# A change to a kernel

A Trainium2 kernel in raw Bass. Each change is traced through the code before it is run; then its result is given, and at the end why.

## The inputs

From the reference program:

~~~python
D_MODEL = 1024
BATCH = 1
SEQ = 256
DEPTH = 1
HEAD_DIM = 64
ROPE_THETA = 10000.0
NORM_EPS = 1e-6
NEG_INF = -1e30
NSA_HEADS = 8
NSA_KV_HEADS = 2
NSA_GROUP = NSA_HEADS // NSA_KV_HEADS
CMP_BLOCK = 32
CMP_STRIDE = 16
SLC_BLOCK = 64
SLC_TOPN = 16
WINDOW = 512
SLC_QBLOCK = 64
WIN_QBLOCK = 128
DSA_HEADS = 8
DSA_KV_RANK = 128
IDX_HEADS = 8
IDX_DIM = 64
DSA_TOPK = 256
DSA_QBLOCK = 128
PEER_HEADS = 8
PEER_KEYS = 128
PEER_EXPERTS = PEER_KEYS * PEER_KEYS
PEER_KEY_DIM = 128
PEER_HALF = PEER_KEY_DIM // 2
PEER_TOPK = 16
PEER_CHUNK = 128
NSA_Q_DIM = NSA_HEADS * HEAD_DIM
NSA_KV_DIM = NSA_KV_HEADS * HEAD_DIM
DSA_Q_DIM = DSA_HEADS * HEAD_DIM
IDX_Q_DIM = IDX_HEADS * IDX_DIM
IN_SPLITS = (NSA_Q_DIM, NSA_KV_DIM, NSA_KV_DIM, NSA_KV_DIM, NSA_KV_DIM, NSA_KV_DIM, NSA_KV_DIM,
             3 * NSA_HEADS, DSA_Q_DIM, DSA_KV_RANK, IDX_Q_DIM, IDX_DIM, IDX_HEADS, 2 * D_MODEL)
D_IN = sum(IN_SPLITS)
kernel_name = "hybrid_nsa_dsa_peer_adaln_block"
def setup_inputs(seed: int = 0) -> dict:
    key = jax.random.key(seed)
    ks = jax.random.split(key, 24)
    L, D = DEPTH, D_MODEL
    nrm = lambda k, shape, std: jax.random.normal(k, shape, jnp.float32) * std
    gain = lambda k, shape: 1.0 + 0.05 * jax.random.normal(k, shape, jnp.float32)
    return {
        "x": nrm(ks[0], (BATCH, SEQ, D), 1.0),
        "c": nrm(ks[1], (BATCH, D), 1.0),
        "ada_w": nrm(ks[2], (L, D, 6 * D), 0.5 * D ** -0.5),
        "ada_b": nrm(ks[3], (L, 6 * D), 0.01),
        "norm1_g": gain(ks[4], (L, D)),
        "w_in": nrm(ks[5], (L, D, D_IN), D ** -0.5),
        "cmp_pos": nrm(ks[6], (L, CMP_BLOCK, HEAD_DIM), 0.1),
        "cmp_w1_k": nrm(ks[7], (L, CMP_BLOCK, HEAD_DIM, HEAD_DIM), (CMP_BLOCK * HEAD_DIM) ** -0.5),
        "cmp_w2_k": nrm(ks[8], (L, HEAD_DIM, HEAD_DIM), HEAD_DIM ** -0.5),
        "cmp_w1_v": nrm(ks[9], (L, CMP_BLOCK, HEAD_DIM, HEAD_DIM), (CMP_BLOCK * HEAD_DIM) ** -0.5),
        "cmp_w2_v": nrm(ks[10], (L, HEAD_DIM, HEAD_DIM), HEAD_DIM ** -0.5),
        "kv_norm_g": gain(ks[11], (L, DSA_KV_RANK)),
        "w_uk": nrm(ks[12], (L, DSA_KV_RANK, HEAD_DIM), DSA_KV_RANK ** -0.5),
        "w_uv": nrm(ks[13], (L, DSA_KV_RANK, HEAD_DIM), DSA_KV_RANK ** -0.5),
        "w_br_nsa": nrm(ks[14], (L, NSA_Q_DIM, D), NSA_Q_DIM ** -0.5),
        "w_br_dsa": nrm(ks[15], (L, DSA_Q_DIM, D), DSA_Q_DIM ** -0.5),
        "w_out": nrm(ks[16], (L, D, D), D ** -0.5),
        "norm2_g": gain(ks[17], (L, D)),
        "peer_wq": nrm(ks[18], (L, D, PEER_HEADS * PEER_KEY_DIM), D ** -0.5),
        "peer_subkeys": nrm(ks[19], (L, PEER_HEADS, 2, PEER_KEYS, PEER_HALF), PEER_HALF ** -0.5),
        "peer_u": nrm(ks[20], (L, PEER_EXPERTS, D), D ** -0.5),
        "peer_v": nrm(ks[21], (L, PEER_EXPERTS, D), 0.5),
        "final_g": gain(ks[22], (D,)),
    }
def setup_inputs(seed=0):
    import zlib
    import numpy as np
    out = dict(_drawn_inputs(seed))
    spreads = {}
    factors = {'ada_b': 4.758,
     'norm1_g': 4.893,
     'cmp_pos': 7.117,
     'cmp_w1_k': 3.693,
     'cmp_w2_k': 3.697,
     'kv_norm_g': 8.0,
     'norm2_g': 3.009}
    for name, (base, spread) in spreads.items():
        noise = np.random.default_rng([zlib.crc32(name.encode()), seed]).standard_normal(out[name].shape)
        drawn = base * np.exp(spread * noise) if base else spread * noise
        out[name] = jnp.asarray(drawn.astype(out[name].dtype))
    for name, factor in factors.items():
        out[name] = (out[name] * factor).astype(out[name].dtype)
    return out
~~~

## The kernel

This version passes the check below. Parts that the changes do not touch are left out, as marked.

~~~python
from contextlib import ExitStack
import concourse.bass as bass
import numpy as np
from concourse import mybir
F32 = mybir.dt.float32
F32R = mybir.dt.float32r
I32 = mybir.dt.int32
U32 = mybir.dt.uint32
ALU = mybir.AluOpType
ACT = mybir.ActivationFunctionType
AX = mybir.AxisListType
P = 128
D = 1024
KT = D // P
T = 256
TT = T // P
DH = 64
HALF = DH // 2
HEADS = 8
# ... lines 20 to 22 left out
CMP_LEN, CMP_STEP = 32, 16
NCMP = T // CMP_STEP - 1
TOPK_DSA = min(256, T // 4)
KEYS = 128
TOPK = 16
SPLITS = (512, 128, 128, 128, 128, 128, 128, 24, 512, 128, 512, 64, 8, 2048)
NAMES = ("q_n", "kc", "vc", "ks", "vs", "kw", "vw", "g_n", "q_d", "ckv", "qi", "ki", "wi", "g_m")
CHUNKS = (("qi",), ("kc", "ks", "kw", "ki", "g_n", "wi"), ("ckv", "vc", "vs", "vw"), ("q_d",), ("q_n",))
START = dict(zip(NAMES, np.cumsum((0,) + SPLITS[:-1]).tolist()))
SIZE = dict(zip(NAMES, SPLITS))
CHUNK_COLS = [sum(SIZE[n] for n in c) for c in CHUNKS]
# ... lines 34 to 57 left out
WSLOTS = 6
# ... lines 59 to 62 left out
SLOT_OF = [POST_SLOT[c] if c in POST_SLOT else n % WSLOTS for n, c in enumerate(LOADS)]
USE_OF = [SLOT_OF[:n].count(SLOT_OF[n]) for n in range(len(LOADS))]
# ... lines 65 to 82 stand in the diff
        jobs.append(("ckv", tt))
    for tt in range(TT):
        jobs.append(("kdvd", tt))
    for r in (4, 5, 6, 7, 8, 9):
# ... lines 87 to 92 stand in the diff
EACH = len(UNITS) // TT
UNIT_GATE = [4 + u if u < EACH else None for u in range(len(UNITS))]
# ... lines 95 to 108 left out
ON_DVE = [v for v in range(FIRST_STEPS) if v % SHARE == SHARE // 2]
# ... lines 110 to 116 stand in the diff
LAST = (STEPS - 2, STEPS - 1)
EARLY_STEPS = 2
FIRST_HALF = STEPS // TT
def build(nc, A, out):
    with ExitStack() as ctx:
        def sb(name, cols, parts=P, dt=F32):
            return ctx.enter_context(nc.sbuf_tensor(name, [parts, cols], dt))
        def sem(name):
            return ctx.enter_context(nc.semaphore(name))
        arena = sb("arena", KEYS * T)
# ... lines 127 to 148 left out
        ident = table("ident")
        x3 = xT[:, :].rearrange("p (k t) -> p k t", k=KT)
        def tiles(t, k):
            return t.rearrange("p (k t) -> p k t", k=k)
        wslot = [t[:, s * WCOLS:(s + 1) * WCOLS] for t in (arena, extra) for s in range(WSLOTS // 2)]
        at = WSLOTS // 2 * WCOLS
# ... lines 155 to 161 stand in the diff
        g2diag = arena[:, at:at + D]
        h2row = [extra[:, 11 * D:12 * D], arena[:, at + 3 * D:at + 4 * D]]
        x1row = [arena[:, at + (4 + tt) * D:at + (5 + tt) * D] for tt in range(TT)]
        sq1 = tiles(arena[:, at + 8 * T:at + 16 * T], KT)
        ada_sum = [arena[:, at + 16 * T + i * 512:at + 16 * T + (i + 1) * 512] for i in range(4)]
# ... lines 167 to 174 stand in the diff
        at += 16 * T
        ckvT = arena[:, at:at + T]
        kdv = arena[:, at + T:at + 2 * T].rearrange("p (a n) -> p a n", a=TT)
        at += 2 * T
        scr = arena[:, at:]
        zv = scr[:, 0:1024].rearrange("p (a n) -> p a n", a=TT)
        zk = scr[:, 1024:1088].rearrange("p (a n) -> p a n", a=TT)
        rope_a = scr[:, 1088:1600]
        rope_b = scr[:, 1600:2112]
# ... lines 184 to 201 stand in the diff
        pcT = [rope_b[:, 256 + i * 128:256 + (i + 1) * 128] for i in range(2)]
        otmp = rq[0]
# ... lines 204 to 217 left out
        at = 96 + 2 * NCAND
# ... lines 219 to 245 left out
        ssb = [ring[:, i * 512:(i + 1) * 512] for i in range(2)]
        pT = [ring[:, 1024 + i * 512:1024 + (i + 1) * 512] for i in range(2)]
        o_nsa = [ring[:, 3072 + i * 512:3072 + (i + 1) * 512] for i in range(2)]
        o_dsa = [rope_a, rope_b]
        BB = [ctx.enter_context(nc.psum_tensor(f"banks{i}", [P, 1024], F32)) for i in range(4)]
        B = [BB[i // 2][:, (i % 2) * 512:(i % 2 + 1) * 512] for i in range(8)]
# ... lines 252 to 260 stand in the diff
        w_in = [sem(f"w_in{s}") for s in range(WSLOTS)]
# ... lines 262 to 269 left out
        roped, job_done, job_out = sem("roped"), sem("job_done"), sem("job_out")
        ck_sum, ck_root, ck_ready = sem("ck_sum"), sem("ck_root"), sem("ck_ready")
        gexp = sem("gexp")
        logit_done, relu_done, relu_used = sem("logit_done"), sem("relu_done"), sem("relu_used")
        blk_ready, hid_done, hid_in, tanh_done = sem("blk_ready"), sem("hid_done"), sem("hid_in"), sem("tanh_done")
        hid_ready, cmpkv_done, cmpkv_ready = sem("hid_ready"), sem("cmpkv_done"), sem("cmpkv_ready")
        cs_done, cs_in, cexp_done, pc_ready = sem("cs_done"), sem("cs_in"), sem("cexp_done"), sem("pc_ready")
        pct_done, pct_ready, oc_done, oc_read = sem("pct_done"), sem("pct_ready"), sem("oc_done"), sem("oc_read")
        vbd_ready = sem("vbd_ready")
        ada_in = [sem(f"ada_in{m}") for m in range(4)]
        s_done, s_masked, p_ready, pt_done = sem("s_done"), sem("s_masked"), sem("p_ready"), sem("pt_done")
        pt_ready, o_unit, o_read = sem("pt_ready"), sem("o_unit"), sem("o_read")
        fill_done, fill_out = sem("fill_done"), sem("fill_out")
        o_ready, ot_done, ot_ready = sem("o_ready"), sem("ot_done"), sem("ot_ready")
# ... lines 284 to 292 left out
        g2_ready = sem("g2_ready")
# ... lines 294 to 311 left out
        def _(sp):
            sp.dma_start(par[:, :], A["par"]).then_inc(par_in, 16)
            sp.dma_start(x3, A["x"].rearrange("(k p) t -> p k t", p=P)).then_inc(x_in, 16)
            for n, (kind, m) in enumerate(LOADS):
# ... lines 316 to 319 left out
                if kind == "win":
                    at = KT * CHUNK_AT[m]
                    dst, src = slot[:, 0:KT * CHUNK_COLS[m]], A["w_in"][:, at:at + KT * CHUNK_COLS[m]]
                else:
                    dst, src = slot, A["w_" + kind][m]
                if kind == "ada" and m < 4:
                    half = WCOLS // 2
                    sp.dma_start(dst[:, 0:half], src[:, 0:half]).then_inc(ada_in[m], 16)
                    dst, src = dst[:, half:], src[:, half:]
# ... lines 329 to 341 left out
            for n in range(TT + 1):
                sp.wait_ge(y_ready, n + 1)
                tt, half = (0, slice(0, D)) if n == 0 else (1, slice((n - 1) * 512, n * 512))
# ... lines 345 to 347 left out
        def _(pe):
# ... lines 349 to 389 left out
            def job(n):
                kind, *what = JOBS[n]
                bank = B[4 + n % 3]
# ... lines 393 to 403 stand in the diff
                    nc.tensor.transpose(bank[:, 0:P], zv[:, tt, 0:P], ident)
                    for g in range(2):
                        last = nc.tensor.transpose(bank[0:DH, (1 + g) * P:(2 + g) * P],
                                                   zv[:, tt, P + g * DH:P + (g + 1) * DH], ident)
                else:
                    tt, = what
                    pe.wait_ge(job_out, n - 1)
                    last = nc.tensor.matmul(bank[:, 0:2 * DH], ckvT[:, tt * P:(tt + 1) * P], wukv, start=True, stop=True)
                last.then_inc(job_done, 1)
            def gate(m):
                w = chunk(pe, "gate", m // 4).rearrange("p (k n) -> p k n", k=KT)
                if m:
                    pe.wait_ge(fill_out, m)
# ... lines 417 to 433 left out
                project_part(1, tt, 4)
# ... lines 435 to 452 stand in the diff
            pe.wait_ge(w1_in, 32)
            pe.wait_ge(blk_ready, 1)
            for v, w1 in enumerate((w1k, w1v)):
                for l in range(CMP_LEN // 2):
# ... lines 457 to 479 stand in the diff
                nc.tensor.transpose(pct_bank[tt][0:HEADS * NCMP, 0:P], pc[:, tt, :], ident).then_inc(pct_done, 1)
            def block_output(tt):
                pe.wait_ge(pct_ready, tt + 1)
                pe.wait_ge(vbd_ready, tt + 1)
                nc.tensor.matmul(B[4][:, :], pcT[tt][0:HEADS * NCMP, :], vbd[0:HEADS * NCMP, :],
                                 start=True, stop=True).then_inc(oc_done, 1)
            pe.wait_ge(job_out, len(JOBS))
            pe.wait_ge(z_read, 10 - 2)
# ... lines 488 to 495 stand in the diff
            block_scores(0)
            gate(2)
# ... lines 498 to 515 stand in the diff
                pe.wait_ge(p_ready, u + 1)
# ... lines 517 to 523 left out
            def unit_output(u):
                b, tt, hp = UNITS[u]
                g = u // 4
                pe.wait_ge(pt_ready, u + 1)
                if hp == 0:
                    if g in (0, 4):
                        pe.wait_ge(oc_read, tt + 1)
# ... lines 531 to 537 stand in the diff
                        else:
                            first = (2 + b) * P + (h // 4) * DH
# ... lines 540 to 542 left out
                                                v, start=(s == 0), stop=(s == tt))
# ... lines 544 to 553 stand in the diff
                    return piece(pe, kind, m).rearrange("p (k n) -> p k n", k=KT)
                return chunk(pe, kind, m // 4).rearrange("p (k n) -> p k n", k=KT)[:, :, (m % 4) * P:(m % 4 + 1) * P]
            def branch(tt, m):
# ... lines 557 to 560 left out
                pe.wait_ge(ot_ready, 2 * (tt + 1))
# ... lines 562 to 602 left out
            def rows(dst, src, tt):
# ... lines 604 to 606 left out
            def value_step(v):
# ... lines 608 to 612 left out
                for half in range(2):
# ... lines 614 to 616 left out
                    if v == STEPS - 1 and half == 0:
                        last.then_inc(first_half_done, 1)
# ... lines 619 to 625 stand in the diff
                    gate(UNIT_GATE[u])
                if 0 <= u - 1 < EACH:
# ... lines 628 to 638 stand in the diff
                mix_out(0, m)
# ... lines 640 to 645 left out
            for m in range(1, KT + 1):
# ... lines 647 to 652 left out
                if m == 3:
                    rows(BB[3], h2, 0).then_inc(h2row_done, 1)
# ... lines 655 to 663 stand in the diff
                    unit_output(UNIT_AT[g - 2 * BEHIND - 2])
# ... lines 665 to 705 left out
        def _(pool):
# ... lines 707 to 738 left out
        def _(act):
            steps = [0]
            def link(ins):
                steps[0] += 1
                ins.then_inc(act_step, 1)
                act.wait_ge(act_step, steps[0])
# ... lines 745 to 764 left out
            nc.scalar.activation(rstd[:, :], B[0][:, 0:T], ACT.Sqrt, bias=eps[:, 0:1], scale=1.0 / D).then_inc(root_ready, 1)
# ... lines 766 to 776 left out
            def job_copy(n):
                kind, *what = JOBS[n]
# ... lines 779 to 816 stand in the diff
                act.wait_ge(fill_done, m + 1)
                for tt in range(TT):
                    last = nc.scalar.activation(gates[tt][:, m, :], B[6 if m else 3][:, tt * P:(tt + 1) * P], ACT.Copy)
                last.then_inc(fill_out, 1)
            act.wait_ge(hid_done, 1)
            gate_copy(0)
            def logit_copy(q):
                ns = (q // 4 + 1) * P
# ... lines 825 to 831 stand in the diff
            def block_copy(tt):
                act.wait_ge(pct_done, tt + 1)
                nc.scalar.activation(pcT[tt][0:HEADS * NCMP, :], pct_bank[tt][0:HEADS * NCMP, 0:P], ACT.Copy).then_inc(pct_ready, 1)
# ... lines 835 to 841 left out
            def unit_exp(u):
                ns = (UNITS[u][1] + 1) * P
                act.wait_ge(s_masked, u + 1)
# ... lines 845 to 849 left out
            def unit_pt(u):
# ... lines 851 to 854 left out
                nc.scalar.activation(pT[u % 2][:, 0:n], B[2 + u % 2][:, 0:n], ACT.Copy).then_inc(pt_ready, 1)
# ... lines 856 to 862 stand in the diff
# ... lines 863 to 866 left out
            def root2(tt):
                act.wait_ge(ssq2_ready, tt + 1)
                nc.scalar.activation(rstd[:, tt * P:(tt + 1) * P], B[2][:, 0:P], ACT.Sqrt, bias=eps[:, 0:1],
                                     scale=1.0 / D).then_inc(root2_ready, 1)
# ... lines 871 to 882 left out
            def h2row_copy(tt):
                act.wait_ge(h2row_done, tt + 1)
                nc.scalar.activation(h2row[tt], (BB[3], BB[0])[tt][:, :], ACT.Copy).then_inc(h2row_out, 1)
# ... lines 886 to 889 left out
            for u in range(EACH + 1):
# ... lines 891 to 894 left out
                if u < EACH:
# ... lines 896 to 906 stand in the diff
# ... lines 907 to 910 left out
            def diagonal(v):
# ... lines 912 to 915 left out
                if v in DVE_NO:
                    nc.scalar.activation(amount[:, v:v + 1], gel[:, v:v + 1], ACT.Copy, scale=weight[:, v:v + 1]).then_inc(amount_ready, 1)
# ... lines 918 to 945 left out
            for g in range(STEPS):
# ... lines 947 to 978 left out
                if g == AT_G2ROW - 1:
                    act.wait_ge(g2_ready, 1)
                    for k in range(KT):
                        nc.scalar.activation(g2diag[:, k * P:(k + 1) * P], ident, ACT.Identity,
                                             scale=mod[:, 5 * KT + k:5 * KT + k + 1]).then_inc(g2diag_ready, 1)
# ... lines 984 to 986 left out
                if g == AT_G2ROW + 3:
                    for k in range(KT):
                        nc.scalar.activation(g2diag[:, k * P:(k + 1) * P], ident, ACT.Identity,
                                             scale=param("gf")[:, k:k + 1]).then_inc(gfdiag_ready, 1)
# ... lines 991 to 1003 left out
        def _(dve):
            steps = [0]
            V = nc.vector
            def link(ins):
                steps[0] += 1
                ins.then_inc(dve_step, 1)
                dve.wait_ge(dve_step, steps[0])
# ... lines 1011 to 1073 left out
            def rope(r):
                c, tt = ROPES[r]
# ... lines 1076 to 1082 stand in the diff
                    dve.wait_ge(z_done, 2 * pos + tt + 1)
                    src = B[(2 * pos + tt) % 4][:, 0:cols]
# ... lines 1085 to 1090 left out
                if r:
                    dve.wait_ge(roped, r)
# ... lines 1093 to 1097 left out
                else:
                    last.then_inc(z_read, 1)
                    read[0] += 1
# ... lines 1101 to 1107 stand in the diff
                rope(r)
# ... lines 1109 to 1113 left out
            for tt in range(TT):
                dve.wait_ge(zv_ready, tt + 1)
                dve.wait_ge(*((ck_sum, tt) if tt else (roped, 4)))
                V.tensor_tensor_reduce(out=rope_a[:, 0:P], in0=zv[:, tt, 0:P], in1=zv[:, tt, 0:P], scale=1.0, scalar=0.0,
                                       op0=ALU.mult, op1=ALU.add, accum_out=small[:, tt:tt + 1]).then_inc(ck_sum, 1)
# ... lines 1119 to 1121 left out
                V.tensor_scalar(zv[:, tt, 0:P], zv[:, tt, 0:P], small[:, 4 + tt:5 + tt], None, ALU.mult).then_inc(ck_ready, 1)
# ... lines 1123 to 1135 stand in the diff
                        last = V.tensor_tensor(dst, src, pos.unsqueeze(1).unsqueeze(1).to_broadcast([DH, 2, NCMP, lh]), ALU.add)
# ... lines 1137 to 1145 left out
            V.tensor_tensor(hid[:, 120:180], hid[:, 60:120], x, ALU.mult).then_inc(hid_in, 1)
# ... lines 1147 to 1149 left out
            V.tensor_copy(hidrep.rearrange("p (g r n) -> p g r n", g=2, r=4),
                          hid[:, 330:360].rearrange("p (g n) -> p g n", g=2).unsqueeze(2).to_broadcast([DH, 2, 4, NCMP])).then_inc(hid_ready, 1)
# ... lines 1152 to 1156 left out
            def score_add(q):
                tt, hp = divmod(q, 4)
# ... lines 1159 to 1165 stand in the diff
                        dve.wait_ge(relu_done, q + 1)
# ... lines 1167 to 1170 left out
                    else:
                        V.scalar_tensor_tensor(sc, r, wh, sc, ALU.mult, ALU.add).then_inc(relu_used, 1)
# ... lines 1173 to 1175 left out
            rows = HEADS * NCMP
            def block_values():
                V.tensor_tensor(vbd[0:rows, :].rearrange("p (h f) -> p h f", h=HEADS),
                                vcmp[0:rows, :].unsqueeze(1).to_broadcast([rows, HEADS, DH]),
                                table("bmask")[0:rows, :].unsqueeze(2).to_broadcast([rows, HEADS, DH]), ALU.mult).then_inc(vbd_ready, 1)
            def block_max(tt):
# ... lines 1182 to 1188 stand in the diff
                dve.wait_ge(cexp_done, tt + 1)
# ... lines 1190 to 1195 left out
                V.tensor_tensor(s, s, csum[:, 0:8].unsqueeze(2).to_broadcast([P, HEADS, NCMP]), ALU.mult).then_inc(pc_ready, 1)
# ... lines 1197 to 1201 left out
                dve.wait_ge(oc_read, tt + 1)
# ... lines 1203 to 1209 stand in the diff
            block_norm(0)
            block_sum(0)
            def finish(g):
# ... lines 1213 to 1219 stand in the diff
                    V.tensor_tensor(o_dsa[tt].rearrange("p (h f) -> p h f", h=HEADS), o,
                                    r.unsqueeze(2).to_broadcast([P, HEADS, DH]), ALU.mult).then_inc(o_read, 1)
                    dve.wait_ge(o_read, g + 1)
                else:
                    link(V.tensor_tensor(r, r, gate3[:, tt, :, BRANCHES[b][3]], ALU.mult))
                    V.tensor_tensor(otmp.rearrange("p (h f) -> p h f", h=HEADS), o,
                                    r.unsqueeze(2).to_broadcast([P, HEADS, DH]), ALU.mult).then_inc(o_read, 1)
                    dve.wait_ge(o_read, g + 1)
                    link(V.tensor_tensor(o_nsa[tt], o_nsa[tt], otmp, ALU.add))
            def unit_mask(u):
                b, tt, hp = UNITS[u]
                ns = (tt + 1) * P
                dve.wait_ge(s_done, u + 1)
                if u >= 2:
                    dve.wait_ge(pt_done, u - 1)
                if u == 0:
# ... lines 1236 to 1242 stand in the diff
                V.tensor_scalar(negmax[:, 2 * (u % 2):2 * (u % 2) + 2], rowmax[:, 2 * (u % 2):2 * (u % 2) + 2], -1.0, None,
                                ALU.mult).then_inc(s_masked, 1)
# ... lines 1245 to 1252 left out
            def heads_done(tt):
                dve.wait_ge(o_read, 3 * (tt + 1))
                V.tensor_copy(small[:, 8:9], small[:, 4:5]).then_inc(o_ready, 1)
# ... lines 1256 to 1264 left out
            def residual(tt, m):
                dve.wait_ge(mo_done, KT * tt + m + 1)
                x = x3[:, m, tt * P:(tt + 1) * P]
                V.scalar_tensor_tensor(x, B[m % 2][:, 0:P], mod[:, 2 * KT + m:2 * KT + m + 1], x, ALU.mult, ALU.add).then_inc(x1_ready, 1)
# ... lines 1269 to 1275 left out
            for u in range(EACH):
# ... lines 1277 to 1279 left out
                for m, k in UNIT_ADA[u]:
# ... lines 1281 to 1293 stand in the diff
            for i in range(4):
# ... lines 1295 to 1525 left out
def first_pieces():
    cols = np.arange(6 * D)
    cols[0:2 * D] = cols[0:2 * D].reshape(2, 4, 2 * P).transpose(1, 0, 2).reshape(-1)
    return cols
def late_pieces(ada_w, w_br, w_out, peer_wq):
    def tiles(w, rows, cols):
        return w[rows, cols].reshape(-1, P, cols.stop - cols.start).transpose(1, 0, 2).reshape(P, D)
# ... lines 1533 to 1537 left out
    return np.stack([source[kind](m, j) for kind, m, j in LATE])
def kernel(**inputs):
# ... lines 1540 to 1544 left out
    def tiles(w):
        return w.reshape(-1, P, w.shape[1]).transpose(1, 0, 2).reshape(P, -1)
# ... lines 1547 to 1552 stand in the diff
        "par": par,
# ... lines 1554 to 1566 stand in the diff
        "subkeys": a["peer_subkeys"][0].transpose(1, 3, 0, 2).reshape(P, HEADS * KEYS),
        "uv": np.concatenate([a["peer_u"][0], a["peer_v"][0]], 1),
# ... lines 1569 to 1580 left out
~~~

## The check

Each version is built for the chip and then run in the instruction-level simulator with its race detector on. The run must end, and the outputs must be finite and agree with the reference within bounds. A version can fail by a data race, a semaphore race, a deadlock, NaN or inf, wrong values, a read of memory that it has not written, or a refusal by the build. The simulator fills memory that was never written with NaN and refuses most reads of bytes that still belong to an earlier tile.

## Change 1, to the kernel above

~~~diff
--- before.py
+++ after.py
@@ -65,18 +65,23 @@
 BEFORE = [max((i for i in range(n) if SLOT_OF[i] == SLOT_OF[n]), default=None) for n in range(len(LOADS))]
 CHUNK_NO = {c: n for n, c in enumerate(LOADS)}
 WCOLS = KT * 512
-QI, QD, QN = 0, 8, 16
-KC, KS, KW, KI, VC, KD = 0, 2, 4, 6, 7, 9
+PAIRS = HEADS // 2
+QI, QD, QN = 0, PAIRS, 2 * PAIRS
+KS, KW, KI, KD = 0, 1, 2, 3
+KC, VC = 0, 2
 ROPES = [(0, 0), (0, 1), (1, 0), (1, 1), (3, 0), (3, 1), ("kd", 0), ("kd", 1), (4, 0), (4, 1)]
 ROPE_HEADS = {0: 8, 1: 7, 3: 8, 4: 8, "kd": 1}
 def transpose_jobs():
     jobs = []
     def heads(r):
         c, tt = ROPES[r]
-        dst, first = {0: ("q", QI), 3: ("q", QD), 4: ("q", QN), 1: ("k", KC), "kd": ("k", KD)}[c]
-        n = ROPE_HEADS[c]
-        for h in range(0, n, 4):
-            jobs.append(("rope", r, h, min(4, n - h), dst, first + h, tt))
+        if c == 1:
+            jobs.append(("rope", r, "c", 0, 2, tt))
+            jobs.append(("rope", r, "k", KS, 3, tt))
+        elif c == "kd":
+            jobs.append(("rope", r, "k", KD, 1, tt))
+        else:
+            jobs.append(("rope", r, "q", {0: QI, 3: QD, 4: QN}[c], PAIRS, tt))
     for r in (0, 1, 2, 3):
         heads(r)
     for tt in range(TT):
@@ -87,6 +92,9 @@
         heads(r)
     return jobs
 JOBS = transpose_jobs()
+CKV_JOB = min(j for j, w in enumerate(JOBS) if w[0] == "ckv")
+KDVD_JOB = min(j for j, w in enumerate(JOBS) if w[0] == "kdvd")
+QN_JOB = min(j for j, w in enumerate(JOBS) if w[0] == "rope" and w[1] == 8)
 BRANCHES = (("slc", QN, KS, 1), ("win", QN, KW, 2), ("dsa", QD, KD, None))
 UNITS = [(b, tt, hp) for tt in range(TT) for b in range(3) for hp in range(HEADS // 2)]
 GROUPS = len(UNITS) // 4
@@ -110,7 +118,7 @@
 ON_PE = [v for v in range(STEPS) if v not in ON_DVE and v != STEPS - 2]
 PE_NO = {v: i for i, v in enumerate(ON_PE)}
 DVE_NO = {v: i for i, v in enumerate(ON_DVE)}
-UNIT_AT = {7 + 3 * i: EACH + i for i in range(EACH)}
+UNIT_AT = {8 + 3 * i: EACH + i for i in range(EACH)}
 AT_OT, AT_BR, AT_OUT, AT_SSQ, AT_WQ, AT_H2ROW = 52, 56, 74, 93, 99, 118
 AT_BLK, AT_X1ROW, AT_G2ROW, AT_OUT0 = 7, 122, 133, 148
 BEHIND = 3
@@ -155,7 +163,7 @@
         hT = tiles(arena[:, at:at + KT * T], KT)
         at += KT * T
         q_at = at
-        q_tile = [tiles(arena[0:DH, at + tt * 24 * P:at + (tt + 1) * 24 * P], 24) for tt in range(TT)]
+        q_tile = [tiles(arena[:, at + tt * 3 * D:at + tt * 3 * D + 3 * PAIRS * P], 3 * PAIRS) for tt in range(TT)]
         oT = tiles(arena[:, at:at + D], KT).rearrange("p (b k) t -> p b k t", b=2)
         q2T = tiles(arena[:, at + D:at + 2 * D], KT)
         sq2 = tiles(arena[:, at + 2 * D:at + 3 * D], KT)
@@ -167,8 +175,9 @@
         at += 24 * T
         g2row = arena[:, at:at + D]
         gfrow = arena[:, at + D:at + 2 * D]
-        kT = tiles(arena[0:DH, at:at + 10 * T], 10)
-        at += 10 * T
+        kT = tiles(arena[:, at:at + 4 * T], 4)
+        kvc = tiles(arena[0:DH, at + 4 * T:at + 8 * T], 4)
+        at += 8 * T
         blk = arena[:, at:at + CMP_LEN * 2 * NCMP].rearrange("p (v l n) -> p v l n", v=2, l=CMP_LEN // 2)
         gates = [tiles(arena[:, at + tt * 16 * P:at + (tt + 1) * 16 * P], 16) for tt in range(TT)]
         sub = [arena[:, at + tt * 2048:at + (tt + 1) * 2048].rearrange("p (s n) -> p s n", n=KEYS) for tt in range(TT)]
@@ -184,18 +193,18 @@
         rq = [scr[:, 2112 + i * 512:2112 + (i + 1) * 512] for i in range(2)]
         hid = scr[0:DH, 3136:3496]
         hidrep = scr[0:DH, 3496:3616]
-        kcmpT = scr[0:DH, 5084:5114]
+        kcmpT = scr[:, 5084:5114]
         csum = best8
         score = scr[:, 3660:4172].rearrange("p (a n) -> p a n", a=TT)
         work = scr[:, 4172:4684].rearrange("p (a n) -> p a n", a=TT)
         wukv = scr[:, 4684:4812]
         vcmp = wukv[:, 0:DH]
-        w2kv = scr[0:DH, 4812:4940]
+        w2kv = scr[0:DH, 5114:5306]
         posT = scr[0:DH, 4940:4972]
         ssig = scr[:, 4972:4972 + TT * 24]
         wis = scr[:, 5020:5020 + TT * HEADS]
         rowsum = scr[:, 5036:5036 + GROUPS * HEADS]
-        assert at + 5114 <= KEYS * T
+        assert at + 5306 <= KEYS * T
         relu = [rope_a, rope_b]
         vbd = rope_a
         pc = rope_b[:, 0:240].rearrange("p (a n) -> p a n", a=TT)
@@ -252,9 +261,10 @@
         acc = [BB[3], BB[2]]
         score_bank = [[BB[1], BB[2]], [BB[1], BB[2]]]
         merge_bank = [[B[4], B[5]], [B[2], B[3]]]
+        turn_bank = [[B[6], B[7]], [B[0], B[1]]]
         o_bank = [B[4], B[5], B[4], B[5], B[4], B[5]]
-        logit_bank = [B[0], B[1], B[2], B[3], B[2], B[3], B[2], B[3]]
-        cs_bank, pct_bank = [B[0], B[4]], [B[2], B[4]]
+        logit_bank = [BB[q % 2] for q in range(4)] + [BB[1 - q % 2] for q in range(4)]
+        cs_bank, pct_bank = [BB[0], BB[2]], [B[2], B[4]]
         logit_relu = [relu[0], relu[1], relu[0], relu[1], ssb[0], ssb[1], ssb[0], ssb[1]]
         par_in, x_in, tab_in, sk_in = sem("par_in"), sem("x_in"), sem("tab_in"), sem("sk_in")
         w1_in, w2_in, out_done = sem("w1_in"), sem("w2_in"), sem("out_done")
@@ -393,11 +403,14 @@
                 if n >= 3:
                     pe.wait_ge(job_out, n - 2)
                 if kind == "rope":
-                    r, h, count, _, _, _ = what
+                    r, to, first, count, _ = what
                     pe.wait_ge(roped, r + 1)
                     for i in range(count):
-                        last = nc.tensor.transpose(bank[0:DH, i * P:(i + 1) * P],
-                                                   rq[r % 2][:, (h + i) * DH:(h + i + 1) * DH], ident)
+                        if to == "c":
+                            last = nc.tensor.transpose(bank[0:DH, i * P:(i + 1) * P], rq[r % 2][:, i * DH:(i + 1) * DH], ident)
+                        else:
+                            pair = i + (1 if JOBS[n - 1][2:3] == ("c",) else 0)
+                            last = nc.tensor.transpose(bank[:, i * P:(i + 1) * P], rq[r % 2][:, pair * P:(pair + 1) * P], ident)
                 elif kind == "ckv":
                     tt, = what
                     pe.wait_ge(ck_ready, tt + 1)
@@ -435,18 +448,17 @@
             for c in range(2):
                 for tt in range(TT):
                     project_part(c, tt, 6)
-            for n in range(0, 4):
+            for n in range(0, 2):
                 job(n)
             project(2, 2)
-            for n in range(4, 8):
+            for n in range(2, CKV_JOB):
                 job(n)
             project(3, 3)
-            job(8)
-            job(9)
+            for n in range(CKV_JOB, KDVD_JOB):
+                job(n)
             project(4, 4)
             pe.wait_ge(w2_in, 48)
-            first_qn = min(j for j, w in enumerate(JOBS) if w[0] == "rope" and w[1] == 8)
-            for n in range(10, first_qn):
+            for n in range(KDVD_JOB, QN_JOB):
                 job(n)
             pe.wait_ge(z_read, 6)
             gate(0)
@@ -457,23 +469,26 @@
                     last = nc.tensor.matmul(B[7][0:DH, 320 + 64 * v:320 + 64 * v + 2 * NCMP], w1[:, l, :], blk[:, v, l, :],
                                             start=(l == 0), stop=(l == CMP_LEN // 2 - 1))
             last.then_inc(hid_done, 1)
-            for n in range(first_qn, len(JOBS)):
+            for n in range(QN_JOB, len(JOBS)):
                 job(n)
             def logits(q):
                 tt, hp = divmod(q, 4)
                 ns = (tt + 1) * P
-                if q == 3:
+                if q == 1:
                     pe.wait_ge(fill_out, 1)
-                if q >= 6:
+                if q in (2, 3, 6, 7):
                     pe.wait_ge(relu_done, q - 1)
                 for i in range(2):
-                    last = nc.tensor.matmul(logit_bank[q][:, i * ns:(i + 1) * ns], q_tile[tt][:, QI + 2 * hp + i, :],
-                                            kT[:, KI, 0:ns], start=True, stop=True)
+                    rows = slice(i * DH, (i + 1) * DH)
+                    last = nc.tensor.matmul(logit_bank[q][:, i * 512:i * 512 + ns], q_tile[tt][rows, QI + hp, :],
+                                            kT[rows, KI, 0:ns], start=True, stop=True)
                 last.then_inc(logit_done, 1)
             def block_scores(tt):
-                for h in range(HEADS):
-                    last = nc.tensor.matmul(cs_bank[tt][:, h * NCMP:(h + 1) * NCMP], q_tile[tt][:, QN + h, :],
-                                            kcmpT[:, (h // 4) * NCMP:(h // 4 + 1) * NCMP], start=True, stop=True)
+                for hp in range(PAIRS):
+                    for i in range(2):
+                        rows = slice(i * DH, (i + 1) * DH)
+                        last = nc.tensor.matmul(cs_bank[tt][:, i * 512 + hp * NCMP:i * 512 + (hp + 1) * NCMP], q_tile[tt][rows, QN + hp, :],
+                                                kcmpT[rows, i * NCMP:(i + 1) * NCMP], start=True, stop=True)
                 last.then_inc(cs_done, 1)
             def block_turn(tt):
                 pe.wait_ge(pc_ready, tt + 1)
@@ -488,8 +503,8 @@
             for q in range(4):
                 logits(q)
             pe.wait_ge(hid_ready, 1)
-            nc.tensor.matmul(B[7][0:DH, P:P + 2 * NCMP], w2kv[:, 0:DH], hid[:, 300:330], start=True, stop=True)
-            nc.tensor.matmul(B[7][0:HEADS * NCMP, T:T + DH], hidrep, w2kv[:, DH:2 * DH], start=True, stop=True).then_inc(cmpkv_done, 1)
+            nc.tensor.matmul(B[7][:, P:P + 2 * NCMP], w2kv[:, 0:2 * DH], hid[:, 300:330], start=True, stop=True)
+            nc.tensor.matmul(B[7][0:HEADS * NCMP, T:T + DH], hidrep, w2kv[:, 2 * DH:3 * DH], start=True, stop=True).then_inc(cmpkv_done, 1)
             gate(1)
             pe.wait_ge(cmpkv_ready, 1)
             pe.wait_ge(relu_done, 4)
@@ -498,18 +513,19 @@
             block_turn(0)
             gate(3)
             block_output(0)
-            def unit_scores(u):
+            def unit_scores(u, i):
                 b, tt, hp = UNITS[u]
                 ns = (tt + 1) * P
                 _, q0, k0, _ = BRANCHES[b]
-                if u >= 2:
+                if i == 0 and tt == 0 and u >= 1:
+                    pe.wait_ge(s_masked, u)
+                if i == 0 and tt == 1:
                     pe.wait_ge(s_masked, u - 1)
-                for i in range(2):
-                    h = 2 * hp + i
-                    kh = k0 if b == 2 else k0 + h // 4
-                    last = nc.tensor.matmul(B[u % 2][:, i * ns:(i + 1) * ns], q_tile[tt][:, q0 + h, :],
-                                            kT[:, kh, 0:ns], start=True, stop=True)
-                last.then_inc(s_done, 1)
+                rows = slice(i * DH, (i + 1) * DH)
+                dst = B[i][:, 0:ns] if tt == 0 else B[u % 2][:, i * ns:(i + 1) * ns]
+                last = nc.tensor.matmul(dst, q_tile[tt][rows, q0 + hp, :], kT[rows, k0, 0:ns], start=True, stop=True)
+                if i == 1:
+                    last.then_inc(s_done, 1)
             def unit_transposes(u):
                 _, tt, _ = UNITS[u]
                 ns = (tt + 1) * P
@@ -531,7 +547,7 @@
                     if g >= 2:
                         pe.wait_ge(o_read, g - 1)
                 for i in range(2):
-                    h = 2 * hp + i
+                    h = PAIRS * i + hp
                     for s in range(tt + 1):
                         if b == 2:
                             v = kdv[:, s, DH:2 * DH]
@@ -544,10 +560,13 @@
                 last.then_inc(o_unit, 1)
             def turn_outputs(tt):
                 pe.wait_ge(o_ready, tt + 1)
+                if tt == 0:
+                    pe.wait_ge(g2_ready, 1)
+                    pe.wait_ge(fill_out, 16)
                 for b in range(2):
                     src = (o_nsa, o_dsa)[b][tt]
                     for k in range(4):
-                        last = nc.tensor.transpose(B[b][:, k * P:(k + 1) * P], src[:, k * P:(k + 1) * P], ident)
+                        last = nc.tensor.transpose(turn_bank[tt][b][:, k * P:(k + 1) * P], src[:, k * P:(k + 1) * P], ident)
                     last.then_inc(ot_done, 1)
             def columns(kind, tt, m):
                 if tt:
@@ -619,7 +638,8 @@
                 last.then_inc(v_used, 1)
             for u in range(EACH + 2):
                 if u < EACH:
-                    unit_scores(u)
+                    unit_scores(u, 0)
+                    unit_scores(u, 1)
                 if u in ADA_AT:
                     ada(ADA_AT[u])
                 if u < EACH:
@@ -628,11 +648,9 @@
                     unit_transposes(u - 1)
                 if u >= 2:
                     unit_output(u - 2)
-            logits(4)
-            logits(5)
+            for q in range(4, 8):
+                logits(q)
             turn_outputs(0)
-            logits(6)
-            logits(7)
             for m in range(KT):
                 branch(0, m)
             for m in range(KT):
@@ -655,9 +673,12 @@
             pe.wait_ge(sub_ready, HEADS)
             for g in range(STEPS + 1):
                 if g in UNIT_AT:
-                    unit_scores(UNIT_AT[g])
+                    assert g - 1 in PE_NO
+                    unit_scores(UNIT_AT[g], 0)
                 if g - 1 in PE_NO and g - 1 >= EARLY_STEPS:
                     value_step(g - 1)
+                if g in UNIT_AT:
+                    unit_scores(UNIT_AT[g], 1)
                 if g - BEHIND - 2 in UNIT_AT:
                     unit_transposes(UNIT_AT[g - BEHIND - 2])
                 if g - 2 * BEHIND - 2 in UNIT_AT:
@@ -779,38 +800,38 @@
                 bank = B[4 + n % 3]
                 act.wait_ge(job_done, n + 1)
                 if kind == "rope":
-                    r, _, count, to, head, tt = what
-                    dst = q_tile[tt][:, head:head + count, :] if to == "q" else kT[:, head:head + count, tt * P:(tt + 1) * P]
-                    last = nc.scalar.activation(dst, bank[0:DH, 0:count * P].rearrange("p (h t) -> p h t", h=count), ACT.Copy)
+                    r, to, first, count, tt = what
+                    dst = (q_tile[tt][:, first:first + count, :] if to == "q" else
+                           (kT if to == "k" else kvc)[:, first:first + count, tt * P:(tt + 1) * P])
+                    src = bank[0:DH, 0:count * P] if to == "c" else bank[:, 0:count * P]
+                    last = nc.scalar.activation(dst, src.rearrange("p (h t) -> p h t", h=count), ACT.Copy)
                 elif kind == "ckv":
                     tt, = what
-                    nc.scalar.activation(kT[:, VC:VC + 2, tt * P:(tt + 1) * P],
+                    nc.scalar.activation(kvc[:, VC:VC + 2, tt * P:(tt + 1) * P],
                                          bank[0:DH, P:3 * P].rearrange("p (h t) -> p h t", h=2), ACT.Copy)
                     last = nc.scalar.activation(ckvT[:, tt * P:(tt + 1) * P], bank[:, 0:P], ACT.Identity, scale=param("kvg"))
                 else:
                     tt, = what
                     last = nc.scalar.activation(kdv[:, tt, :], bank[:, 0:2 * DH], ACT.Copy)
                 last.then_inc(job_out, 1)
-            for n in range(0, 4):
+            for n in range(0, 2):
                 job_copy(n)
             for tt in range(TT):
                 act.wait_ge(z_done, 4 + tt + 1)
                 nc.scalar.activation(zv[:, tt, :], B[tt][:, :], ACT.Copy).then_inc(zv_ready, 1)
-            for n in range(4, 8):
+            for n in range(2, CKV_JOB):
                 job_copy(n)
             for tt in range(TT):
                 act.wait_ge(ck_sum, tt + 1)
                 nc.scalar.activation(small[:, 2 + tt:3 + tt], small[:, tt:tt + 1], ACT.Sqrt,
                                      bias=eps[:, 0:1], scale=1.0 / P).then_inc(ck_root, 1)
-            for n in range(8, len(JOBS) - 4):
+            for n in range(CKV_JOB, QN_JOB):
                 job_copy(n)
             nc.scalar.activation(small[:, 9:10], eps[:, 0:1], ACT.Tanh)
-            for n in range(len(JOBS) - 4, len(JOBS) - 2):
-                job_copy(n)
+            job_copy(QN_JOB)
             act.wait_ge(hid_in, 1)
             nc.scalar.activation(hid[:, 120:180], hid[:, 120:180], ACT.Tanh, scale=float(np.sqrt(2.0 / np.pi))).then_inc(tanh_done, 1)
-            for n in range(len(JOBS) - 2, len(JOBS)):
-                job_copy(n)
+            job_copy(QN_JOB + 1)
             act.wait_ge(zk_ready, 2)
             nc.scalar.activation(ssig.rearrange("p (a n) -> p a n", a=TT), zk[:, :, 0:24], ACT.Exp, scale=-1.0).then_inc(gexp, 1)
             def gate_copy(m):
@@ -825,7 +846,9 @@
                 act.wait_ge(logit_done, q + 1)
                 if q >= 2:
                     act.wait_ge(relu_used, q - 1)
-                nc.scalar.activation(logit_relu[q][:, 0:2 * ns], logit_bank[q][:, 0:2 * ns], ACT.Relu, scale=DH ** -0.5).then_inc(relu_done, 1)
+                nc.scalar.activation(logit_relu[q][:, 0:2 * ns].rearrange("p (i n) -> p i n", i=2),
+                                     logit_bank[q][:, :].rearrange("p (i n) -> p i n", i=2)[:, :, 0:ns],
+                                     ACT.Relu, scale=DH ** -0.5).then_inc(relu_done, 1)
             def block_exp(tt):
                 act.wait_ge(cs_in, tt + 1)
                 nc.scalar.activation(pc[:, tt, :], pc[:, tt, :], ACT.Exp, scale=DH ** -0.5).then_inc(cexp_done, 1)
@@ -856,7 +879,7 @@
             def turn_copies(tt):
                 for b in range(2):
                     act.wait_ge(ot_done, 2 * tt + b + 1)
-                    nc.scalar.activation(oT[:, b, :, :], B[b][:, :].rearrange("p (k t) -> p k t", k=4), ACT.Copy).then_inc(ot_ready, 1)
+                    nc.scalar.activation(oT[:, b, :, :], turn_bank[tt][b][:, :].rearrange("p (k t) -> p k t", k=4), ACT.Copy).then_inc(ot_ready, 1)
             def open_gates(tt):
                 for i in range(KT // 2):
                     g = gates[tt].rearrange("p (b m) t -> p b m t", b=2)[:, :, 2 * i:2 * i + 2, :]
@@ -896,11 +919,9 @@
                     gate_copy(UNIT_GATE[u])
             act.wait_ge(fill_out, 16)
             open_gates(0)
-            logit_copy(4)
-            logit_copy(5)
+            for q in range(4, 8):
+                logit_copy(q)
             turn_copies(0)
-            logit_copy(6)
-            logit_copy(7)
             open_gates(1)
             nc.scalar.activation(small[:, 9:10], eps[:, 0:1], ACT.Sqrt)
             for k in range(KT):
@@ -1076,7 +1097,7 @@
                 n = ROPE_HEADS[c]
                 cols = n * DH
                 if c == "kd":
-                    dve.wait_ge(job_out, 10 + tt + 1)
+                    dve.wait_ge(job_out, KDVD_JOB + tt + 1)
                     src = kdv[:, tt, 0:DH]
                 else:
                     pos = c
@@ -1101,7 +1122,10 @@
                     dve.wait_ge(z_read, read[0])
                 if r >= 2:
                     dve.wait_ge(job_done, 1 + max(j for j, w in enumerate(JOBS) if w[0] == "rope" and w[1] == r - 2))
-                V.tensor_tensor(rq[r % 2][:, 0:cols], rope_a[:, 0:cols], rope_b[:, 0:cols], ALU.add).then_inc(roped, 1)
+                last = V.tensor_tensor(rq[r % 2][:, 0:cols], rope_a[:, 0:cols], rope_b[:, 0:cols], ALU.add)
+                if c in (1, "kd"):
+                    last = V.tensor_tensor(rq[r % 2][:, cols:cols + DH], rope_a[:, cols - DH:cols], rope_b[:, cols - DH:cols], ALU.add)
+                last.then_inc(roped, 1)
             read = [0]
             dve.wait_ge(tab_in, 16)
             for r in range(2):
@@ -1123,13 +1147,13 @@
             dve.wait_ge(ck_ready, 2)
             for r in range(4, 8):
                 rope(r)
-            dve.wait_ge(job_out, 10)
+            dve.wait_ge(job_out, KDVD_JOB)
             dve.wait_ge(w2_in, 48)
             for v, first in enumerate((KC, VC)):
                 for half in range(2):
                     for odd in range(2):
                         lh = CMP_STEP // 2
-                        src = kT[:, first:first + 2, half * CMP_STEP:half * CMP_STEP + NCMP * CMP_STEP].rearrange(
+                        src = kvc[:, first:first + 2, half * CMP_STEP:half * CMP_STEP + NCMP * CMP_STEP].rearrange(
                             "p g (n l o) -> p g n l o", l=lh, o=2)[:, :, :, :, odd]
                         dst = blk[odd * DH:(odd + 1) * DH, v, half * lh:(half + 1) * lh, :].rearrange("p l (g n) -> p g n l", g=2)
                         pos = posT[:, half * CMP_STEP:(half + 1) * CMP_STEP].rearrange("p (l o) -> p l o", o=2)[:, :, odd]
@@ -1159,7 +1183,7 @@
                 ns = (tt + 1) * P
                 sc = score[:, tt, 0:ns]
                 for i in range(2):
-                    h = 2 * hp + i
+                    h = PAIRS * i + hp
                     r = logit_relu[q][:, i * ns:(i + 1) * ns]
                     wh = wis[:, tt * HEADS + h:tt * HEADS + h + 1]
                     if i == 0:
@@ -1182,7 +1206,9 @@
                 dve.wait_ge(cs_done, tt + 1)
                 s = pc[:, tt, :].rearrange("p (h n) -> p h n", h=HEADS)
                 add = table("cmp_add").rearrange("p (a n) -> p a n", a=TT)[:, tt, :].unsqueeze(1).to_broadcast([P, HEADS, NCMP])
-                link(V.tensor_tensor(s, cs_bank[tt][:, 0:rows].rearrange("p (h n) -> p h n", h=HEADS), add, ALU.add))
+                link(V.tensor_tensor(s.rearrange("p (i h) n -> p i h n", i=2),
+                                     cs_bank[tt][:, :].rearrange("p (i n) -> p i n", i=2)[:, :, 0:PAIRS * NCMP].rearrange("p i (h n) -> p i h n", h=PAIRS),
+                                     add.rearrange("p (i h) n -> p i h n", i=2), ALU.add))
                 link(V.tensor_reduce(csum[:, 0:8], s, AX.X, ALU.max))
                 V.tensor_tensor(s, s, csum[:, 0:8].unsqueeze(2).to_broadcast([P, HEADS, NCMP]), ALU.subtract).then_inc(cs_in, 1)
             def block_norm(tt):
@@ -1203,7 +1229,7 @@
             for q in range(4):
                 score_add(q)
             dve.wait_ge(cmpkv_done, 1)
-            V.tensor_copy(kcmpT, B[7][0:DH, P:P + 2 * NCMP]).then_inc(cmpkv_ready, 1)
+            V.tensor_copy(kcmpT, B[7][:, P:P + 2 * NCMP]).then_inc(cmpkv_ready, 1)
             link(V.tensor_copy(vcmp[0:rows, :], B[7][0:rows, T:T + DH]))
             block_values()
             block_max(0)
@@ -1213,7 +1239,8 @@
                 b, tt, _ = UNITS[4 * g]
                 dve.wait_ge(o_unit, 4 * g + 4)
                 r = recip[:, 0:HEADS]
-                link(V.tensor_scalar(r, rowsum[:, g * HEADS:(g + 1) * HEADS], 1e-30, None, ALU.max))
+                link(V.tensor_scalar(r.rearrange("p (i j) -> p i j", i=2), rowsum[:, g * HEADS:(g + 1) * HEADS].rearrange("p (j i) -> p i j", i=2),
+                                     1e-30, None, ALU.max))
                 link(V.reciprocal(r, r))
                 o = o_bank[g][:, :].rearrange("p (h f) -> p h f", h=HEADS)
                 if b == 2:
@@ -1236,7 +1263,8 @@
                     dve.wait_ge(pct_ready, 1)
                 for i in range(2):
                     mask = work[:, tt, 0:ns] if b == 2 else table("cmask")[:, T - ns:T]
-                    last = V.tensor_tensor_reduce(out=ssb[u % 2][:, i * ns:(i + 1) * ns], in0=B[u % 2][:, i * ns:(i + 1) * ns], in1=mask,
+                    src = B[i][:, 0:ns] if tt == 0 else B[u % 2][:, i * ns:(i + 1) * ns]
+                    last = V.tensor_tensor_reduce(out=ssb[u % 2][:, i * ns:(i + 1) * ns], in0=src, in1=mask,
                                                   scale=DH ** -0.5, scalar=-3.0e38, op0=ALU.add, op1=ALU.max,
                                                   accum_out=rowmax[:, 2 * (u % 2) + i:2 * (u % 2) + i + 1])
                 link(last)
@@ -1281,13 +1309,13 @@
                     ada_step(m, k)
                 if u >= 6 and (u - 6) % 4 == 0:
                     finish((u - 6) // 4)
-            finish(2)
-            heads_done(0)
             dve.wait_ge(ada_done, 12)
             link(V.tensor_tensor(mod[:, 2 * KT:6 * KT], B[7][:, 2 * KT:6 * KT], param("ada_b")[:, 2 * KT:6 * KT], ALU.add))
             link(V.tensor_scalar(scale2[:, :], mod[:, 4 * KT:5 * KT], 1.0, None, ALU.add))
             V.tensor_tensor(scale2[:, :], scale2[:, :], param("g2"), ALU.mult).then_inc(g2_ready, 1)
             dve.wait_ge(g2_ready, 1)
+            finish(2)
+            heads_done(0)
             dve.wait_ge(fill_done, 16)
             for q in range(4, 8):
                 score_add(q)
@@ -1547,6 +1575,9 @@
     def blocks(w):
         return np.stack([tiles(w[:, i:i + 512]) for i in range(0, w.shape[1], 512)])
     w_in = a["w_in"][0]
+    def columns(n):
+        w = w_in[:, START[n]:START[n] + SIZE[n]]
+        return w.reshape(D, 2, PAIRS, DH).transpose(0, 2, 1, 3).reshape(D, -1) if n in ("q_n", "q_d", "qi") else w
     par = np.concatenate([feature_tiles(a["c"][0]), feature_tiles(a["ada_b"][0]), feature_tiles(a["norm1_g"][0]),
                           feature_tiles(a["norm2_g"][0]), feature_tiles(a["final_g"]), a["kv_norm_g"][0][:, None]], 1)
     arrays = {
@@ -1554,13 +1585,13 @@
         "tab": constants(),
         "x": a["x"][0].T,
         "w_ada": blocks(a["ada_w"][0][:, first_pieces()]),
-        "w_in": np.concatenate([tiles(np.concatenate([w_in[:, START[n]:START[n] + SIZE[n]] for n in c], 1)) for c in CHUNKS], 1),
+        "w_in": np.concatenate([tiles(np.concatenate([columns(n) for n in c], 1)) for c in CHUNKS], 1),
         "w_gate": blocks(w_in[:, START["g_m"]:]),
         "w_br": np.stack([tiles(a["w_br_nsa"][0]), tiles(a["w_br_dsa"][0])]),
         "w_out": blocks(a["w_out"][0]),
         "w_wq": blocks(a["peer_wq"][0]),
         "w_ukv": np.concatenate([a["w_uk"][0], a["w_uv"][0]], 1),
-        "cmp_w2": np.concatenate([a["cmp_w2_k"][0], a["cmp_w2_v"][0]], 1),
+        "cmp_w2": np.concatenate([a["cmp_w2_k"][0], a["cmp_w2_k"][0], a["cmp_w2_v"][0]], 1),
         "cmp_pos": a["cmp_pos"][0].T,
         "cmp_w1_k": a["cmp_w1_k"][0].reshape(CMP_LEN // 2, P, DH).transpose(1, 0, 2),
         "cmp_w1_v": a["cmp_w1_v"][0].reshape(CMP_LEN // 2, P, DH).transpose(1, 0, 2),
~~~

### Trace

1. The hunks in order.
 - Constants and `transpose_jobs`: heads are handled in pairs. `kT` keeps ks, kw, ki, kd; kc and vc go to `kvc`.
 - `CKV_JOB`, `KDVD_JOB`, `QN_JOB` replace literals. `UNIT_AT` starts at 8, was 7.
 - Layout: `q_tile` and `kT` on 128 partitions, new `kvc`, `kcmpT` on 128, `w2kv` moved and widened.
 - Banks: `turn_bank`; `logit_bank` and `cs_bank` become bank pairs.
 - PE: `job`, job ranges, `logits`, `block_scores`, the cmpkv matmuls, `unit_scores(u, i)`, head index in `unit_output`, waits in `turn_outputs`, order of logits 4..7, the unit call split around `value_step`.
 - ACT: `job_copy`, its ranges, `logit_copy`, `turn_copies`, order.
 - DVE: kd wait, extra add in `rope`, blk source, `score_add`, `block_max`, the `kcmpT` copy, `finish`, `unit_mask`, ada/g2 moved before `finish(2)`.
 - Host: `columns`, doubled `cmp_w2_k`.

2. Job list. r0, r1 give jobs 0, 1; r2, r3 give "c","k" at 2,3 and 4,5; ckv 6,7; kdvd 8,9; r4, r5 at 10,11; kd at 12,13; qn at 14,15. So CKV_JOB=6, KDVD_JOB=8, QN_JOB=14, length 16. PE issues 0-1, 2-5, 6-7, 8-13, 14-15. ACT copies 0-1, 2-5, 6-13, 14, 15, the same order. kdvd waits `job_out, n - 1`: job 8 needs 7 copies (ckv job 6), job 9 needs 8. The kd rope waits 9 and 10, matching jobs 8 and 9. The blk build waits 8 copies, covering kc (jobs 2, 4) and vc (6, 7).

3. Does each pair transpose read the right columns? c=1 holds kc, ks, kw, ki in 448 columns. The extra add writes columns 448:512 from `rope_a[:, cols - DH:cols]`, i.e. ki again. For job 3, `JOBS[n - 1][2:3] == ("c",)`, so pairs 1,2,3 are columns 128:512: ks, kw, ki|ki. For kd, job 12 follows a "q" job and job 13 a "k" job, so pair 0 is kd|kd, with columns 64:128 from the second add. Job 0 looks at JOBS[-1], a "q". All bytes read are written.

4. `last.then_inc(roped, 1)` sits on the second add only. The Trainium skill's PSUM page calls the VectorE queue strict FIFO, and the two adds write disjoint columns, so roped covers both. The rq reuse wait still takes the largest job of r-2, the "k" job.

5. Layout in columns. With `at` = 12288 at hT, q starts at 14336, kT at 20480, blk at 22528, ckvT at 26624, scr at 27136. The end is 27136+5306 = 32442, under 32768. rowsum is 5036:5084, kcmpT 5084:5114, w2kv 5114:5306: disjoint. q_tile[0] is 14336:15872, q_tile[1] is 17408:18944.

6. Does q_tile on partitions 64..127 hit another live tile? ada_sum[0], 18432:18944, covers q_tile[1]'s QN pairs. It already covered q_tile[1] heads 8 to 11 on partitions 0..63, which were live until the second half, so its use must end before those jobs; QN is now among the last jobs. sq1 is the norm1 square. oT, q2T and sq2 lie in 14336:17408, after tt=0's use. h2row[1] and x1row share columns with q_tile[1] in either layout. No newly overlapped live tile shows.

7. Head order. `columns` puts head 4i+hp at position 2hp+i, so pair hp has group 0 on rows 0..63 and group 1 on rows 64..127. `score_add`, `unit_output` use `PAIRS * i + hp`. block_scores writes column i*512+hp*15, and block_max maps (i h) back to natural head order. `finish` reads rowsum as (j i) into (i j); this is right if the unseen `unit_exp` still stores column 2hp+i, which the earlier `finish` required. The three operands of block_max have three free dimensions, within the three 3-D patterns the skill's DVE operand page gives.

8. Row tiles. The skill's PSUM page says matmuls from different row tiles into one bank at the same time collide. logits: i goes to `i * 512`, a separate bank. block_scores: the same. unit_scores with tt=0: `B[i]`, separate. With tt=1 both halves go to `B[u % 2]`: does anything keep them apart? `value_step(g - 1)` is issued between, guarded by `assert g - 1 in PE_NO`, and g-1 ≥ 7 passes EARLY_STEPS. The body of value_step is left out; its gathered 128-row operand would occupy all row groups, so the two halves cannot run together. That is the purpose of the split.

9. Does the assert hold? g-1 runs 7, 10, ..., 40. SHARE and FIRST_STEPS are left out. With SHARE = 6 the DVE steps are 3 mod 6 and 7+3i gives residues 1 and 4, clear, while the older 6+3i would have hit 3. Shifting the start by one agrees with such a value, but it cannot be proved.

10. Bank reuse by logits. q=0 takes B0,B1; z_read 8 was waited. q=1 takes B2,B3 after `fill_out, 1` frees B3. q=2, 3 wait relu_done 1 and 2. q=4 takes BB[1], after pt copies (unit_output(11) waited pt_ready 12). q=5 takes BB[0], after mask 11 (p_ready 12). q=6, 7 wait relu_done 5 and 6, the copies of 4 and 5. The span read by ACT crosses two banks; the skill's advanced page allows one instruction to read several PSUM banks.

11. unit_scores waits. u=1 waits s_masked 1, so unit 0's read is done before both banks are rewritten; u=11 waits 11. DVE mask u-1 needs s_done u and pt_done u-2, the latter from transposes(u-3), issued earlier. No cycle. At u=12 the wait is s_masked 11, but p_ready 12 already implies mask 11. u=14 waits 13, freeing B0 from unit 12.

12. The split delays s_done until after value_step(g-1). Could that step need DVE or ACT work queued behind mask(u) or exp(u)? DVE and ACT loop positions are left out. The transposes come only at g+5, so the natural positions of mask and exp lie after the work for step g-1. The question stays open on unseen lines, with no printed evidence of a cycle.

13. `turn_outputs(0)` uses B6 and B7. `fill_out, 16` frees B6; g2_ready follows the DVE read of B7. DVE reaches g2 after ada_done 12, without waiting for finish(2). The DVE ada steps lie in the unit loop and the PE ada calls in its `ADA_AT` branch, ahead of turn_outputs. logits(7) needs only relu_done 6, and logit_copy(6) needs relu_used 5 from score_add(4), after finish(2), which waits o_unit 12 already issued. ACT reaches turn_copies after all four relus, so ot_ready also covers BB[0] and BB[1] before branches.

14. cs_bank[0] = BB[0]: relu_done 4 precedes it, and pc_ready in block_turn precedes unit 0. cs_bank[1] adds B5 at about g=7; group 3's output to B5 comes at g=16. The earlier merges and `o_bank[1]` outputs feed value steps already issued.

15. cmpkv: `w2kv[:, 0:2 * DH]` by hid gives [128, 30] with k duplicated. Columns 128:158 and 256:320 of B7 are disjoint. The copy to kcmpT covers 128 partitions, and rows 64..127 use columns 15:30, group 1. w2kv is [64, 192], as the host array; the DMA line is left out.

16. Weighing: no fault follows from the printed lines. The riskiest access is tt=1's pair of row-tiled matmuls in one bank, closed by `value_step(g - 1)` between `unit_scores(UNIT_AT[g], 0)` and `unit_scores(UNIT_AT[g], 1)`. What remains is the unseen loop order and SHARE. The forecast is a pass.

Verdict before the run: it passes the check (chance of passing: 80 in 100).

### Result

The version failed with a data race.

~~~text
PsumBankConflict: PSUM bank conflict (core 0): PE WRITE(banks0) and the earlier PE WRITE(banks0) both use PSUM bank 0, partitions 0-31, and nothing orders them: the earlier instruction is PE instruction #693 and engine PE is only synchronized with PE instructions through #674. PSUM collision: two Tensor Engine matmuls from different row tiles (stationary operands at SBUF partitions 0 and 64, tiling mode 64x128) write the same PSUM bank quadrant (partitions 0-127 and 0-127) without ordering. The PE array runs different row tiles of one tiling mode concurrently; on trn2 this is NRT error 1004 (PSUM_COLLISION) at 4 or more fp32 columns per matmul and silently wrong sums at 1-2 columns.
Prior Instruction I-1172 :  PE Matmult wait:S[s_masked]>=11 out=[dt.float32@banks0_set:[[1024, 128], [1, 256]]] in=[dt.float32@arena_set+20480:[[32768, 64], [1, 256]], dt.float32@arena_set+18432:[[32768, 64], [1, 128]]] start_tensor_calc=True stop_tensor_calc=True tile_size=(64, 128) tile_position=(0, 0) 
Current Instruction I-1176 :  PE Matmult out=[dt.float32@banks0_set+256:[[1024, 128], [1, 256]]] in=[dt.float32@arena_set+2117632:[[32768, 64], [1, 256]], dt.float32@arena_set+2115584:[[32768, 64], [1, 128]]] start_tensor_calc=True stop_tensor_calc=True tile_size=(64, 128) tile_position=(64, 0)  update:S[s_done]++1
~~~

## Trying a fix

The message names two PE writes of bank 0: the prior one, #693, takes rows 0 to 63 into columns 0:256, the current one rows 64 to 127 into 256:512. The prior wait `s_masked`>=11 is `u - 1`, so u=12, first of tt=1. Its tiles agree: `kT` at 20480 and `q_tile[1]` QN at 17408+8*128=18432. The change put the two heads on different row tiles but left both in `B[u % 2]`. The `value_step(g - 1)` between the calls gives only queue order; PE is synchronized only through #674. The repair can make the second half wait for the first half's completion. A PE semaphore does this without claiming another bank. The printed tt=0 scores, `logits` and `block_scores` give each row tile its own bank.

~~~diff
--- before.py
+++ after.py
@@ -302,4 +302,5 @@
         g2diag_ready, g2row_done, g2row_out = sem("g2diag_ready"), sem("g2row_done"), sem("g2row_out")
         g2_ready = sem("g2_ready")
+        low_rows_done = sem("low_rows_done")
         first_half_done, last_ready, last_amount = sem("first_half_done"), sem("last_ready"), sem("last_amount")
         last_u = [sem(f"last_u{i}") for i in range(len(LAST))]
@@ -522,4 +523,6 @@
                 if i == 0 and tt == 1:
                     pe.wait_ge(s_masked, u - 1)
+                if i == 1 and tt == 1:
+                    pe.wait_ge(low_rows_done, u - EACH + 1)
                 rows = slice(i * DH, (i + 1) * DH)
                 dst = B[i][:, 0:ns] if tt == 0 else B[u % 2][:, i * ns:(i + 1) * ns]
@@ -527,4 +530,6 @@
                 if i == 1:
                     last.then_inc(s_done, 1)
+                elif tt == 1:
+                    last.then_inc(low_rows_done, 1)
             def unit_transposes(u):
                 _, tt, _ = UNITS[u]
~~~

The increment sits on the first matmul and fires at its completion; the second waits for counts 1 to 12 as u runs 12 to 23 in order. Each next increment is issued after the previous wait, so no semaphore race arises. The wait depends only on earlier PE work and closes no cycle. One semaphore is added; the total is not fully printed. The remaining risk is a later fault hidden by this stop, such as `s_done` arriving after the value step, or a bank clash in left-out lines. Chance of passing: 85 in 100.

The patched version passed the check.

The run confirms that a completion wait between the two halves satisfies the check, and that the added semaphore fits the build; the patched version was not run on a chip. The patch cures the fault: half 1 cannot start before half 0 has ended. It gives up any overlap of the two row tiles at `tt == 1`. Whether the split around `value_step(g - 1)` is still needed was not tested. The printed lines show no second place to mend.

## Why change 1 failed

The rule is in the message and on the Trainium skill's PSUM page: different row tiles may not write one bank at the same time, and software must separate them. In the earlier kernel `q_tile` and `kT` lay on `arena[0:DH`, one row tile for both halves, where program order suffices. Unordered collisions at 4 or more fp32 columns per matmul do raise error 1004 on trn2, but whether the intervening step would have kept these two apart on a chip was not run and is not settled.

The trace in hindsight. Step 8 failed. It found the right pair and asked the right question, then closed it with "its gathered 128-row operand would occupy all row groups, so the two halves cannot run together". Most of the body of `value_step`, its operands included, is left out, so that operand was a guess. Nor did an intervening matmul stand in for a completion wait in the check: the message has PE synchronized only through #674. The Trainium skill's tensor engine page has MATMULs start and complete in program order, yet those on different row tiles start about 4 ns apart, which is overlap.

The printed code showed the gap. Half 0 has no `then_inc`, and the only PE waits in `unit_scores` are on `s_masked` under `i == 0`. Step 16 then named this same access as closed by that call. Step 8's treatment of `tt == 0`, `logits` and `block_scores` stands, since each half there has its own bank. Step 9's doubt about the assert did not matter: the program was built and reached this pair.

To carry over. When matmul operands are packed onto different row tiles, as here onto partitions 0 and 64, list every pair of matmuls from different row tiles that write the same PSUM bank and 32-partition quadrant. For each pair in one tiling mode, look for a wait, direct or through another engine, or an explicit drain, that makes the second start after the first has completed; another matmul issued between them did not count as ordering here.
